# A change to a kernel

A Trainium2 kernel in raw Bass. Each change is traced through the code before it is run; then its result is given, and at the end why.

## The inputs

From the reference program:

~~~python
D_MODEL = 1024
BATCH = 1
SEQ = 256
DEPTH = 2
GRID_W = 64
HEAD_DIM = 128
ATTN_WIDTH = D_MODEL
N_HEADS = ATTN_WIDTH // HEAD_DIM
N_KV_HEADS = 2
GROUP = N_HEADS // N_KV_HEADS
KV_WIDTH = N_KV_HEADS * HEAD_DIM
Q_BLOCK = 128
ROPE_THETA = 10000.0
ROPE_HALF = HEAD_DIM // 2
POOL_WINDOWS = (2, 4, 8, 16)
N_POOL_GROUPS = 4
POOL_WIDTH = D_MODEL // 2
POOL_GROUP_DIM = POOL_WIDTH // N_POOL_GROUPS
IN_COLS = ATTN_WIDTH + 2 * KV_WIDTH + POOL_WIDTH + 2 * D_MODEL
N_PEER_HEADS = 8
PEER_QUERY_DIM = 512
SUBKEY_DIM = PEER_QUERY_DIM // 2
N_KEYS = 128
N_EXPERTS = N_KEYS * N_KEYS
PEER_TOPK = 16
TOKEN_BLOCK = 128
N_ADA = 6
EPS = 1e-6
CTX_LEN = 256
N_HEADS_2 = 16
HEAD_DIM_2 = D_MODEL // N_HEADS_2
D_FF = 2816
N_MIXERS = 2
NA_KH_MAX = 8
NA_KW = 16
NA_QC = 16
NA_KBW = 2 * NA_KW
CONV_W = 3
ROPE_BASE = 10000.0
N_MOD = 9
N_NA_LAYERS = (DEPTH + N_MIXERS - 1) // N_MIXERS
N_CONV_LAYERS = DEPTH // N_MIXERS
DN_ALPHA = (2.0 * DEPTH) ** 0.25
LN_EPS = 1e-6
def setup_inputs(seed=0):
    out = dict(first_inputs(seed))
    for name, value in second_inputs(seed + 1).items():
        if name != "x":
            out[name + "_2"] = value
    return out
def setup_inputs(seed=0):
    import zlib
    import numpy as np
    out = dict(_drawn_inputs(seed))
    spreads = {}
    factors = {'ada_b': 3.935,
     'norm_mix_w': 3.745,
     'q_norm_w': 8.0,
     'k_norm_w': 8.0,
     'pool_scale': 4.09,
     'norm_ffn_w': 2.795,
     'ctx_2': 200.0,
     'ada_b_2': 4.44,
     'na_rpb_2': 64.0,
     'c_ctx_2': 8.0}
    for name, (base, spread) in spreads.items():
        noise = np.random.default_rng([zlib.crc32(name.encode()), seed]).standard_normal(out[name].shape)
        drawn = base * np.exp(spread * noise) if base else spread * noise
        out[name] = jnp.asarray(drawn.astype(out[name].dtype))
    for name, factor in factors.items():
        out[name] = (out[name] * factor).astype(out[name].dtype)
    return out
~~~

## The kernel

This version passes the check below. Parts that the changes do not touch are left out, as marked.

~~~python
from collections import namedtuple
import numpy as np
import concourse.bass as bass
from concourse import mybir
from concourse.alu_op_type import AluOpType as ALU
F32 = mybir.dt.float32
F32R = mybir.dt.float32r
U32 = mybir.dt.uint32
ACT = mybir.ActivationFunctionType
AX = mybir.AxisListType
P = 128
D = 1024
KT = D // P
T = 256
TT = T // P
DEPTH = 2
GRID_W = 64
# ... lines 18 to 22 left out
PEER_HEADS, TOPK, KEYS = 8, 16, 128
LISTS = 2 * PEER_HEADS
QK_HEADS = HEADS + KV_HEADS
HEADS2, HEAD_DIM2 = 16, 64
FF_TILES = 22
ROWS = T // GRID_W
NA_KW = 16
# ... lines 30 to 121 left out
    at, out = 0, {}
# ... lines 123 to 129 left out
    at, out = 0, {}
# ... lines 131 to 142 left out
        self.at = {}
    def __call__(self, name, k=1):
        self.at[name] = self.at.get(name, 0) + k
        return self.at[name]
def build(nc, ctx, stream, columns, tables, x_in, ctx_in, rpb, h_spill, out):
    stages, ring, _ = plan()
    place = {(st.name, k): q for q, (st, k) in ring.items()}
    made = operands_made()
# ... lines 151 to 154 left out
    def sem(name):
        return ctx.enter_context(nc.semaphore(name))
    X = sb("X", [P, KT, T])
    XH = sb("XH", [P, KT, T], F32R)
    XL = sb("XL", [P, KT, T], F32R)
# ... lines 160 to 163 left out
    side = sb("side", [P, 3072])
# ... lines 165 to 169 left out
    HOT = BATCH * P
# ... lines 171 to 173 left out
    HS = side[:, 5 * HOT:5 * HOT + 2 * T].rearrange("p (n w) -> p n w", w=T)
# ... lines 175 to 179 left out
    ident = sb("ident", [P, P])
    iota = sb("iota", [P, P])
    mean_d = sb("mean_d", [P, P])
    head_pick = sb("head_pick", [P, 2 * QK_HEADS - 1])
    eps = sb("eps", [P, 1])
    cs = sb("cs", [P, 3, KT])
    mod1 = sb("mod1", [P, DEPTH, 48])
    mod2 = sb("mod2", [P, DEPTH, 72, 2])
    mod2_flat = mod2[:, :, :, :].rearrange("p l n c -> p (l n c)")
    scale = sb("scale", [P, KT])
    coef = sb("coef", [P, 2, KT])
    view_coef = sb("view_coef", [P, 2, KT])
    routed = sb("routed", [P, 3, T])
    rows = sb("rows", [P, 2 * KT * P // 4])
    GROUPS, GROUP = 4, 32
# ... lines 195 to 201 stand in the diff
    def tiles(at, n, w=T):
        return arena[:, at:at + n * w].rearrange("p (n w) -> p n w", w=w)
    def spread(view, n):
        return view.unsqueeze(1).broadcast_to([P, n, view.shape[-1]])
    def column(name, k=0, n=1):
        at = col_at[name][0]
        return cols[:, at + k:at + k + n]
    gates = arena[:, :].rearrange("p (t j) -> p t j", j=KEYS)
    PROJ, SQ, QW, ROT, ROPED, RMS = 0, 8192, 10752, 13312, 15872, 18432
# ... lines 211 to 214 left out
    MODUL, ATTNO = 12288, 8192
# ... lines 216 to 221 left out
    QT, KTL, VT, KTC, VTC, TMP, VNAT = 16384, 18432, 20480, 22528, 24576, 26624, 28672
    ZSQ = VNAT
# ... lines 224 to 249 left out
    tables_loaded = sem("tables_loaded")
# ... lines 251 to 255 left out
    block_turned = sem("block_turned")
    block_placed = sem("block_placed")
    mod_ready = sem("mod_ready")
# ... lines 259 to 268 stand in the diff
    centred = sem("centred")
    act_fn = sem("act_fn")
    ah_ready = sem("ah_ready")
# ... lines 272 to 294 left out
    sum_copied = [sem(f"sum_copied{i}") for i in range(TT)]
# ... lines 296 to 303 left out
    onehots_ready = sem("onehots_ready")
    unweighted_ready = sem("unweighted_ready")
    weighted_ready = sem("weighted_ready")
# ... lines 307 to 312 stand in the diff
    gate_banks_free = sem("gate_banks_free")
    evacuated = sem("evacuated")
    view_step = sem("view_step")
    view_ready = sem("view_ready")
# ... lines 317 to 320 left out
    SLOTS = 4
    BATCHES = T // BATCH
    block = ctx.enter_context(nc.Block())
# ... lines 324 to 329 stand in the diff
    @block.sync
    def _(sp):
        seen = Seen()
# ... lines 333 to 341 left out
        sp.dma_start(ident[:, :], tables[:, tab_at["ident"][0]:tab_at["ident"][0] + P]).then_inc(prepared, 16)
        sp.dma_start(iota[:, :], tables[:, tab_at["iota"][0]:tab_at["iota"][0] + P]).then_inc(prepared, 16)
        sp.dma_start(X[:, :, :], x_in).then_inc(x_loaded, 16)
        def load_h(l, j):
            sp.dma_start(HV[:, j % 4, :], h_spill[j, :, :]).then_inc(h_loaded[j % 4], 16)
        def load_values(l):
            st = stages[f"expert_v.{l}"]
            sp.wait_ge(onehots_free, 2 + BATCHES * (l + 1))
            for j in range(8):
                if j >= 4:
                    sp.wait_ge(gate_done, KEYS * l + j - 3)
                sp.wait_ge(h_stored[j % 2], 16 * (KEYS // 2 * l + j // 2 + 1))
                load_h(l, j)
                load(st.q + j)
            for n in range(2):
                sp.wait_ge(h_stored[n], 16 * KEYS // 2 * (l + 1))
            with sp.Fori(0, KEYS // 4 - 2) as i:
                for b in range(4):
                    sp.wait_ge(gate_done, KEYS * l + 8 + b - 3 + 4 * i)
# ... lines 361 to 397 left out
        for k in range(0, KT, 2):
            sp.wait_ge(x_done, KT * DEPTH + k + 2)
            sp.dma_start(out[:, k:k + 2, :], X[:, k:k + 2, :]).then_inc(stored, 16)
        sp.wait_ge(stored, 16 * KT // 2)
    @block.gpsimd
    def _(pool):
        pool.memset(mean_d[:, :], 1.0 / D).then_inc(constants_set, 1)
        pool.memset(eps[:, :], EPS).then_inc(constants_set, 1)
# ... lines 406 to 411 left out
        for l in range(DEPTH):
            if l:
                pool.wait_ge(space_free, l)
            pool.dma_start(A(TAB1, 2 * T + P + POOL_GROUPS * T),
                           tables[:, at1:at1 + 2 * T + P + POOL_GROUPS * T]).then_inc(tables_loaded, 16)
            U = stages[f"expert_u.{l}"]
# ... lines 418 to 423 stand in the diff
        for qb in range(TT):
            for r2 in range(2):
                row = 2 * qb + r2
                dst = arena[64 * r2:64 * r2 + 64, BIAS + qb * HEADS2 * T:BIAS + (qb + 1) * HEADS2 * T]
                pool.dma_start(dst.rearrange("p (h r) -> p h r", h=HEADS2),
                               rpb[:, :, (7 - row) * GRID_W:(7 - row + ROWS) * GRID_W]).then_inc(bias_loaded, 16)
        pool.wait_ge(xl_ready, made["ffn.0.0"])
        pool.tensor_scalar(tiles(CTX, KT), tiles(CTX, KT), ALPHA, None, ALU.mult).then_inc(view_ready, 1)
        for n, name in enumerate(("ffn.0.0.x", "qkv", "ffn.0.1", "ffn.1.0", "conv_in", "ffn.1.1")):
            pool.wait_ge(xl_ready, made[name])
            pool.wait_ge(view_coef_ready, n + 1)
            for k in range(KT):
                pool.wait_ge(view_step, KT * n + k + 1)
                pool.tensor_scalar(X[:, k, :], X[:, k, :], view_coef[:, 1, k:k + 1], None, ALU.add)\
                    .then_inc(view_ready, 1)
    @block.scalar
    def _(act):
        seen = Seen()
        steps = Steps()
        raws = {}
        def hi(st, k, i=0, per=0):
            s, q = st.s + k, place[st.name, k]
            for half in range(2):
# ... lines 447 to 450 left out
                act.activation(wh[:, n % 4, :], raw[:, q % 4, HALF * half:HALF * (half + 1)],
                               ACT.Copy).then_inc(hi_ready, 1)
# ... lines 453 to 460 left out
            def step(k, i, per):
                hi(st, k + 1, i, per)
                take(k, i, per)
# ... lines 464 to 482 left out
        def to_arena(at, func=ACT.Copy, scale=1.0):
# ... lines 484 to 487 left out
        def pairs(st, nin, func, hooks=None, then=None, opened=False):
# ... lines 489 to 492 left out
            def first(j, i, body):
# ... lines 494 to 525 left out
        def operand(ks, source, shift=None, pair=first_pair):
            for k in ks:
                act.wait_ge(m_ready, seen("m_ready"))
                if shift is None:
                    act.activation(pair[0][:, k, :], source[:, k, :], ACT.Copy).then_inc(xh_ready, 1)
                else:
                    act.activation(pair[0][:, k, :], source[:, k, :], ACT.Identity, bias=shift(k)).then_inc(xh_ready, 1)
        def squares(view, sq, semaphore, name):
            for k in range(KT):
                if name is not None:
                    act.wait_ge(semaphore, seen(name))
                act.activation(A(sq + k * T, T), view[:, k, :], ACT.Square).then_inc(squares_ready, 1)
        def root(bank, dst):
            act.wait_ge(stat_ready, seen("stat_ready"))
# ... lines 540 to 554 stand in the diff
                act.activation(token_sums[:, 0, HALF * half:HALF * (half + 1)], banks[half][:, :],
                               ACT.Copy).then_inc(sum_copied[0], 1)
        act.wait_ge(prepared, 48)
        act.wait_ge(constants_set, 5)
        for k, name in enumerate(("c", "c_2", "c_ctx")):
            last = act.activation(cs[:, k, :], column(name, 0, KT), ACT.Silu)
# ... lines 561 to 564 left out
        act.activation(vectors[:, :, 2], cs[:, 0, :], ACT.Copy).then_inc(silu_ready, 1)
        def copy_block(n, used):
            act.wait_ge(raw_used, used)
            act.activation(rows[:, (n % 2) * BLOCK:(n % 2 + 1) * BLOCK], banks[6 + n % 2][:, 0:BLOCK],
                           ACT.Copy).then_inc(block_copied, 1)
        def place_block(n, nv, dst):
# ... lines 571 to 573 left out
            act.activation(dst.rearrange("p (g f v) -> p g f v", f=2, v=nv), turned[:, :, :, row:row + nv],
                           ACT.Copy).then_inc(block_placed, 1)
# ... lines 576 to 579 left out
        rms = A(RMS, T)
        modul = tiles(MODUL, KT)
# ... lines 582 to 587 left out
        hi(stages["w_in.0"], 0)
        hi(stages["w_in.0"], 1)
        act.wait_ge(x_loaded, 16)
# ... lines 591 to 597 stand in the diff
            act.wait_ge(group_free, 2 + st.g + QK_HEADS)
            act.activation(tiles(SQ, QK_HEADS), tiles(PROJ, QK_HEADS), ACT.Square).then_inc(head_squares, 1)
            product(st, to_arena(PROJ), 12, 14)
            act.wait_ge(v_transposed, seen("v_transposed"))
            act.activation(A(VN, 512), banks[7][:, :], ACT.Copy).then_inc(v_ready, 1)
            act.wait_ge(head_sums, l + 1)
            act.activation(arena[0:QK_HEADS, RMS:RMS + T], banks[6][0:QK_HEADS, 0:T], ACT.Sqrt,
                           bias=eps[0:QK_HEADS, 0:1]).then_inc(head_rms, 1)
# ... lines 606 to 608 left out
            def exps(h):
# ... lines 610 to 612 left out
                for qb in range(TT):
                    if hh >= 2:
                        act.wait_ge(transposed, hh - 1)
                    act.activation(A(PR + (h % 2) * 512 + qb * T, T), banks[(0, 1, 4, 5)[h % 4]][:, qb * T:(qb + 1) * T],
                                   ACT.Exp, bias=small[:, o + 2 + qb:o + 3 + qb], scale=softmax_scale,
                                   accum_out=small[:, o + 4 + qb:o + 5 + qb]).then_inc(exp_done, 1)
            exps(0)
            exps(1)
            for h in range(HEADS):
# ... lines 622 to 625 left out
                act.activation(A(PT + (h % 2) * 512, 512), banks[2 + h % 2][:, :], ACT.Copy).then_inc(pt_copied, 1)
# ... lines 627 to 629 left out
                act.activation(XH[:, h, :], banks[6 + h % 2][:, 0:T], ACT.Copy).then_inc(xh_ready, 1)
# ... lines 631 to 639 left out
            operand(range(KT), modul)
            def square_tile(k, bank, released):
                act.wait_ge(group_free, released)
                act.activation(arena[:, bass.ds(SQ + k * T, T)].unsqueeze(1), X[:, bass.ds(k, 1), :],
# ... lines 644 to 650 stand in the diff
            for c in range(4):
                if c == 3:
                    hi(U, 0)
                for tt in range(TT):
                    if tt == 0:
# ... lines 656 to 658 left out
                    act.activation(A(SCORES + tt * LISTS * KEYS + c * 512, 512), banks[6 + tt][:, :],
                                   ACT.Copy).then_inc(route_evacuated, 1)
            def row_highs(j, i=0):
                act.wait_ge(gate_done, KEYS * l + j + 1 + 4 * i)
                if j >= 2:
                    act.wait_ge(halves_free, SLOTS + 2 * (V.s + j - 2 + 1) + 8 * i)
                act.activation(AH[:, j % 2, :], AP_[:, j % 2, :], ACT.Copy).then_inc(row_high, 1)
            first, first_block = l * BATCHES, 6 + BLOCKS_PER_LAYER * l
            used = stages[MIXED_ADA[l][0]].r
            for u in range(KEYS):
# ... lines 669 to 674 left out
                if 0 <= b < BATCHES:
                    act.wait_ge(unweighted_ready, first + b + 1)
                    act.wait_ge(onehots_free, first + b + 1)
# ... lines 678 to 683 left out
                if l or u >= 2:
                    act.wait_ge(h_stored[u % 2], 16 * (KEYS // 2 * l + u // 2))
                act.activation(HS[:, u % 2, :], banks[4 + (U.g + u) % 2][:, 0:T], ACT.Gelu).then_inc(group_free, 1)
                b = u - GATES_FROM - 2
                if 0 <= b < BATCHES:
                    act.wait_ge(onehots_free, 2 + first + b + 1)
                    act.activation(A(b * HOT, HOT), banks[b % 2][:, :], ACT.Copy).then_inc(gate_banks_free, 1)
# ... lines 691 to 694 left out
                if n is not None:
                    place_block(first_block + n, *block_home(first_block + n))
                if u in EXP_AT:
                    act.wait_ge(top_shifted, seen("top_shifted"))
                    w = A(CHOICES + 384 * EXP_AT.index(u) + 256, P)
# ... lines 700 to 712 stand in the diff
            hi(stages["ffn.0.0" if l else "w_in.1"], 1)
        ctx_tiles, modul, rms = tiles(CTX, KT), tiles(TMP, KT), A(RMS2, T)
        def shift_of(l, base, side):
            return lambda k: mod2[:, l, base + k:base + k + 1, side]
        shift = lambda k: coef[:, 1, k:k + 1]
        def stream_root(bank, updates):
            if updates:
                act.wait_ge(view_ready, 1 + KT * updates)
            root(bank, rms)
        def layer_norm(updates, func=ACT.Silu):
# ... lines 723 to 732 stand in the diff
            hooks[6 + n] = lambda n=n: operand((2 * n, 2 * n + 1), modul, shift_of(0, 0, 0), second_pair)
        pairs(stages["ffn.0.0"], 2, ACT.Silu, hooks, then=stages["ffn.0.0.x"], opened=True)
        def context_squares():
            seen("stat_ready")
            squares(ctx_tiles, ZSQ, centred, "centred")
# ... lines 738 to 755 left out
        def values(kts):
            for kt in kts:
                for c in range(2):
                    act.wait_ge(v_transposed, seen("v_transposed"))
                    act.activation(A(VNAT + kt * D + c * 512, 512), banks[6 + c][:, :], ACT.Copy).then_inc(v_ready, 1)
# ... lines 761 to 765 left out
        def exps2(h):
# ... lines 767 to 769 left out
            for qb in range(TT):
                if h >= 2:
                    act.wait_ge(transposed, DEPTH * HEADS + 2 * (h - 1))
                act.activation(A(PR2 + (h % 2) * 1024 + qb * 512, 512), banks[4 * (h % 2) + qb][:, :], ACT.Exp,
                               bias=small[:, o + 2 + qb:o + 3 + qb], scale=1.0,
# ... lines 775 to 819 left out
    def _(dve):
        seen = Seen()
        steps = Steps()
        tt_op = dve.tensor_tensor
        MUL, ADD, SUB = ALU.mult, ALU.add, ALU.subtract
        def step(ins):
            ins.then_inc(dve_step, steps.one())
        def settle():
            dve.wait_ge(dve_step, steps.n)
        def lo(st, k, i=0, per=0):
            s, q = st.s + k, place[st.name, k]
            for half in range(2):
                n = 2 * s + half
                dve.wait_ge(hi_ready, n + 1 + 2 * per * i)
                tt_op(wl[:, n % 4, :], raw[:, q % 4, HALF * half:HALF * (half + 1)], wh[:, n % 4, :].bitcast(F32),
                      SUB).then_inc(lo_ready, 1)
# ... lines 836 to 868 left out
        def pairs(st, nin, combine, hooks=None, then=None, opened=False):
# ... lines 870 to 873 left out
            def first(j, i, body):
# ... lines 875 to 917 left out
        def rest(ks, source, shift=None, pair=first_pair):
            for k in ks:
                dve.wait_ge(xh_ready, seen("xh_ready"))
                high = pair[0][:, k, :].bitcast(F32)
                if shift is None:
                    tt_op(pair[1][:, k, :], source[:, k, :], high, SUB).then_inc(xl_ready, 1)
                else:
                    dve.scalar_tensor_tensor(pair[1][:, k, :], source[:, k, :], shift(k), high, ADD,
                                             SUB).then_inc(xl_ready, 1)
        def scaled(ks, src, dst, factor, over=None):
            for k in ks:
# ... lines 929 to 932 left out
                ins.then_inc(m_ready, 1)
        def operand(src, dst, factor, shift, over=None, pair=first_pair):
            scaled((0, 1), src, dst, factor, over)
            for k in range(KT):
                rest((k,), dst, shift, pair)
                if k + 2 < KT:
                    scaled((k + 2,), src, dst, factor, over)
        def invert(rms):
# ... lines 941 to 951 stand in the diff
            if weight is not None:
                step(tt_op(dst, dst, weight, MUL))
                settle()
        def add_bias(l, which, placed):
            dve.wait_ge(block_placed, placed)
            if which == 1:
                step(tt_op(mod1[:, l, :], mod1[:, l, :], column(f"ada_b.{l}", 0, 48), ADD))
# ... lines 959 to 962 left out
        def stream_sum(factor, view, semaphore):
# ... lines 964 to 967 left out
            for k in range(KT):
                if k % 2 == 0:
                    dve.wait_ge(sum_turned, seen("sum_turned"))
                dve.scalar_tensor_tensor(view[:, k, :], turned_sum(k), factor(k), view[:, k, :], MUL,
                                         ADD).then_inc(semaphore, 1)
# ... lines 973 to 978 stand in the diff
            if l == 0:
                add_bias(0, 1, 6)
            shift1, scale1, gate1 = (lambda k, a=a: mod1[:, l, a + k:a + k + 1] for a in (0, 8, 16))
            shift2, _, _ = (lambda k, a=a: mod1[:, l, a + k:a + k + 1] for a in (24, 32, 40))
            modul = tiles(MODUL, KT)
            factor = lambda k: scale[:, k:k + 1]
            if l == 0:
# ... lines 986 to 993 stand in the diff
            dve.wait_ge(tables_loaded, 16 * (l + 1))
            dve.tensor_scalar(A(QW, 8 * T), A(PROJ, 8 * T), column(f"q_norm.{l}"), None, MUL).then_inc(weighted, 1)
            dve.tensor_scalar(A(QW + 8 * T, 2 * T), A(PROJ + 8 * T, 2 * T), column(f"k_norm.{l}"), None,
                              MUL).then_inc(weighted, 1)
# ... lines 998 to 1004 left out
            dve.reciprocal(inverse, inverse).then_inc(head_inverse, 1)
            product(st, None, 16, 17)
            for c in range(5):
                dve.wait_ge(swapped, seen("swapped"))
                tt_op(tiles(SQ + 512 * c, 2), banks[TURN_BANKS[c]][:, :].rearrange("p (n w) -> p n w", w=T),
                      spread(sin1, 2), MUL).then_inc(turned_used, 1)
# ... lines 1011 to 1024 left out
            for c in range(5):
                dve.wait_ge(inverse_spread, 5 * l + c + 1)
                tt_op(A(ROPED + 512 * c, 512), A(ROT + 512 * c, 512), banks[TURN_BANKS[c]][:, :],
                      MUL).then_inc(roped, 1)
# ... lines 1029 to 1063 left out
            for h in range(HEADS):
# ... lines 1065 to 1068 left out
                dve.wait_ge(xh_ready, seen("xh_ready"))
                tt_op(XL[:, h, :], banks[6 + h % 2][:, 0:T], XH[:, h, :].bitcast(F32), SUB).then_inc(xl_ready, 1)
# ... lines 1071 to 1073 left out
            for g in range(POOL_GROUPS):
                dve.tensor_scalar(modul[:, g, :], banks[g // 2][:, (g % 2) * T:(g % 2 + 1) * T],
                                  column(f"pool_scale.{l}", g), None, MUL).then_inc(m_ready, 1)
# ... lines 1077 to 1089 left out
            for b in range(4):
# ... lines 1091 to 1093 left out
                for k in (2 * b, 2 * b + 1):
                    tt_op(modul[:, k, :], tiles(ATTNO, KT)[:, k, :], A(PROJ + (24 + k) * T, T), ADD)\
                        .then_inc(m_ready, 1)
                if b:
                    rest((2 * b - 2, 2 * b - 1), modul)
            rest((KT - 2, KT - 1), modul)
            product(stages[f"w_out.{l}"], residual(lambda k: mod1[:, l, bass.ds(16 + k, 1)]),
# ... lines 1101 to 1108 stand in the diff
            fed = [1]
            def feed():
                lo(U, fed[0])
                fed[0] += 1
            for tt in range(TT):
                RI, RJ, RW = (CHOICES + 384 * tt + P * n for n in range(3))
                scores = tiles(SCORES + tt * LISTS * KEYS, LISTS, KEYS)
# ... lines 1116 to 1200 left out
            for tt in range(TT):
# ... lines 1202 to 1207 left out
                tt_op(w3, w3, small[:, 8:16].unsqueeze(2).broadcast_to([P, PEER_HEADS, TOPK]),
                      MUL).then_inc(choices_ready, 1)
                dve.wait_ge(choices_ready, TT * l + tt + 1)
# ... lines 1211 to 1223 left out
            first = l * BATCHES
            keys = spread(iota[:, :], BATCH)
            for b in range(BATCHES):
                feed()
                if b or l:
                    dve.wait_ge(weighted_ready, first + b)
                tt_op(batch(unweighted), keys, over_tokens(0, b), ALU.is_equal).then_inc(unweighted_ready, 1)
                dve.wait_ge(onehots_free, first + b + 1)
# ... lines 1232 to 1234 left out
            def gated(j, i=0, more=0):
                dve.wait_ge(h_loaded[j % 4], 16 * (KEYS // 4 * l + j // 4 + 1) + 16 * i)
                tt_op(AP_[:, j % 2, :].unsqueeze(2), HV[:, j % 4, :].unsqueeze(2),
                      gates[:, :, bass.ds(j + more, 1)], MUL).then_inc(gate_done, 1)
            def row_lows(j, i=0):
                dve.wait_ge(row_high, KEYS * l + j + 1 + 4 * i)
                if j >= 2:
                    dve.wait_ge(halves_free, SLOTS + 2 * (V.s + j - 2 + 1) + 8 * i)
                tt_op(AL[:, j % 2, :], AP_[:, j % 2, :], AH[:, j % 2, :].bitcast(F32), SUB).then_inc(row_ready, 1)
            if l == 0:
                add_bias(1, 1, 12)
                scale_plus_one(scale[:, :], mod1[:, 1, 8:16], column("norm_mix.1", 0, KT))
# ... lines 1247 to 1252 stand in the diff
            row_lows(0)
            gated(1)
# ... lines 1255 to 1290 stand in the diff
                dve.memset(view_coef[:, 1, :], 0.0).then_inc(view_coef_ready, 1)
            else:
                dve.tensor_scalar(view_coef[:, 1, :], column(bias, 0, KT), ALPHA, None, MUL)\
                    .then_inc(view_coef_ready, 1)
            settle()
        def residual_factor(l, base, side, res):
            step(dve.tensor_scalar(scale[:, :], modulation(l, base, 2, side), res, None, MUL))
            settle()
        def centre(view, tile_wise=True):
            dve.wait_ge(stat_ready, seen("stat_ready"))
            for k in range(KT):
                tt_op(view[:, k, :], view[:, k, :], banks[6][:, 0:T], SUB).then_inc(centred, 1)
            seen("stat_ready")
        def update_view(ks):
            for k in ks:
                dve.scalar_tensor_tensor(X[:, k, :], X[:, k, :], view_coef[:, 0, k:k + 1], rms, MUL, MUL)\
# ... lines 1307 to 1316 stand in the diff
        def pieces(at, src, over, shift, pair):
            out = {}
            for n in range(5):
                def piece(n=n):
                    if n:
                        rest((2 * n - 2, 2 * n - 1), modul, shift, pair)
# ... lines 1323 to 1336 left out
        dve.wait_ge(view_ready, 1)
# ... lines 1338 to 1352 left out
        dve.wait_ge(view_ready, 1 + KT)
# ... lines 1354 to 1373 left out
        def rope2(at, cos, sin, c, n):
# ... lines 1375 to 1378 left out
            tt_op(x, banks[c][:, :].rearrange("p (n w) -> p n w", w=T), spread(sin, 2), MUL).then_inc(turned_used, 1)
            dve.wait_ge(turned_used, 5 * DEPTH + n + 1)
            tt_op(x, x, tiles(TMP, 2), ADD).then_inc(roped, 1)
            dve.wait_ge(roped, 5 * DEPTH + n + 1)
# ... lines 1383 to 1390 left out
        def maxes2(h):
            o = (h % 2) * 8
            for qb in range(TT):
                bank = banks[4 * (h % 2) + qb]
                dve.wait_ge(scores_ready, DEPTH * HEADS + 2 * h + qb + 1)
                step(tt_op(bank[:, 0:T], bank[:, 0:T], A(BIAS + (qb * HEADS2 + h) * T, T), ADD))
            for qb in range(TT):
                dve.wait_ge(dve_step, steps.n - 1)
                step(dve.reduce_max(small[:, o + qb:o + qb + 1], banks[4 * (h % 2) + qb][:, :], AX.X))
            settle()
            dve.tensor_scalar(small[:, o + 2:o + 4], small[:, o:o + 2], -1.0, None, MUL).then_inc(negmax_ready, 1)
        def normalise2(h):
            o = (h % 2) * 8
            dve.wait_ge(exp_done, 2 * (DEPTH * HEADS + h + 1))
            step(dve.reciprocal(small[:, o + 6:o + 8], small[:, o + 4:o + 6]))
            settle()
            for qb in range(TT):
                p = A(PR2 + (h % 2) * 1024 + qb * 512, 512)
                dve.tensor_scalar(p, p, small[:, o + 6 + qb:o + 7 + qb], None, MUL).then_inc(probs_ready, 1)
        maxes2(0)
# ... lines 1411 to 1423 stand in the diff
        def coefficients(l, which, next_l, next_base):
            name = (f"ln_g.{l}.{which}", f"ln_b.{l}.{which}")
            operand_coefficients(next_l, next_base, 0, *name)
            stream_coefficients(*name)
# ... lines 1428 to 1436 stand in the diff
                if after is not None:
                    dve.wait_ge(view_ready, 1 + KT * updates)
# ... lines 1439 to 1442 left out
            dve.wait_ge(view_ready, 1 + KT * updates)
# ... lines 1444 to 1462 left out
        def convolve(k):
# ... lines 1464 to 1472 left out
            tt_op(modul[:, k, :], conv[:, k, :], b_gate[:, k, :], MUL).then_inc(m_ready, 1)
# ... lines 1474 to 1476 left out
        rest((0, 1, 2, 3, 4, 5), modul)
        convolve(KT - 1)
        rest((6, 7), modul)
        dve.wait_ge(view_ready, 1 + 5 * KT)
        residual_factor(1, 24, 0, 1.0)
        coefficients(1, 1, 1, 48)
        product(stages["conv_o"], residual(lambda k: scale[:, bass.ds(k, 1)]), then=stages["ffn.1.1"])
# ... lines 1484 to 1492 stand in the diff
        acts = [0]
        pe.sem_inc(halves_free, SLOTS)
        pe.sem_inc(onehots_free, 2)
        pe.sem_inc(group_free, 2)
        pe.sem_inc(gate_banks_free, 2)
        def three(out, n, a, b, moving_h, moving_l, start, stop, check=False):
            pe.matmul(out, wh[:, n % 4, a:b], moving_h, start=start, stop=False, skip_group_check=check)
            pe.matmul(out, wh[:, n % 4, a:b], moving_l, start=False, stop=False, skip_group_check=check)
            return pe.matmul(out, wl[:, n % 4, a:b], moving_h, start=False, stop=stop, skip_group_check=check)
        def tile(st, k, i, per, out, pair):
            awaited = st.name in made and k == 0 and per == 0
            for half in range(2):
                n = 2 * (st.s + k) + half
                pe.wait_ge(lo_ready, n + 1 + 2 * per * i)
                for kk in range(4):
                    kt = 4 * half + kk
                    if awaited:
                        pe.wait_ge(xl_ready, made[st.name] - KT + kt + 1)
# ... lines 1511 to 1548 left out
        def pairs(st, nin, hooks=None, pair=first_pair, before_acc=None):
# ... lines 1550 to 1553 left out
            def first(j, i, body):
# ... lines 1555 to 1585 left out
        def turn_sum():
            for half in range(2):
                n = seen("sum_copied")
                for tt in range(TT):
                    pe.wait_ge(sum_copied[tt], n)
                for o in range(4 * half, 4 * half + 4):
                    for tt in range(TT):
                        last = pe.transpose(turned_sum(o)[:, tt * P:(tt + 1) * P], token_sums[:, tt, o * P:(o + 1) * P],
                                            ident[:, :])
                    if o % 2:
                        last.then_inc(sum_turned, 1)
        def column_mean(view, bank, semaphore, name):
            for k in range(KT):
                pe.wait_ge(semaphore, seen(name))
                last = pe.matmul(bank[:, 0:T], mean_d[:, :], view[:, k, :], start=k == 0, stop=k == KT - 1)
# ... lines 1601 to 1623 stand in the diff
                pe.wait_ge(block_placed, n - 1)
            for f in range(2):
                last = pe.transpose(banks[2 + n % 2][:, f * P:(f + 1) * P],
                                    rows[:, (n % 2) * BLOCK + f * P:(n % 2) * BLOCK + (f + 1) * P], ident[:, :])
# ... lines 1628 to 1639 left out
            ada_unit(k // KT, k % KT, stages["ada1.0"].q + k)
            if k > KT and k % KT == 1:
                turn_block(k // KT - 1)
# ... lines 1643 to 1649 stand in the diff
            for g in range(KV_HEADS):
                for kt in range(TT):
                    last = pe.transpose(banks[7][:, (g * 2 + kt) * P:(g * 2 + kt + 1) * P],
                                        A(PROJ + (10 + g) * T + kt * P, P), ident[:, :])
# ... lines 1654 to 1699 left out
            for h in range(HEADS):
# ... lines 1701 to 1706 left out
                if h >= 2:
                    pe.wait_ge(xl_ready, made[f"attn_o.{l}"] - HEADS + h - 1)
# ... lines 1709 to 1723 left out
            pe.wait_ge(xl_ready, made[f"pool_o.{l}"])
            for k in range(POOL_GROUPS):
# ... lines 1726 to 1732 stand in the diff
            for c in range(4):
                q = st.q + c
                pe.wait_ge(raw_ready[q % 4], 16 * (q // 4 + 1))
                for tt in range(TT):
                    if c:
                        pe.wait_ge(route_evacuated, 8 * l + 2 * (c - 1) + tt + 1)
# ... lines 1739 to 1744 left out
                    last.then_inc(route_scores if tt == 0 else raw_used, 1)
            U, V = stages[f"expert_u.{l}"], stages[f"expert_v.{l}"]
            first, first_block = l * BATCHES, 6 + BLOCKS_PER_LAYER * l
            def spread_choices(b):
                pe.wait_ge(gate_banks_free, first + b + 1)
                pe.wait_ge(onehots_ready, first + b + 1)
                pe.wait_ge(weighted_ready, first + b + 1)
# ... lines 1752 to 1789 left out
        ctx_tiles, X_ = tiles(CTX, KT), X[:, :, :]
# ... lines 1791 to 1797 left out
            column_mean(ctx_tiles, banks[6], evacuated, "evacuated")
# ... lines 1799 to 1841 left out
        def scores2(h):
            hh = DEPTH * HEADS + h
            part = slice(64 * (h % 2), 64 * (h % 2) + 64)
            for qb in range(TT):
# ... lines 1846 to 1848 left out
                bank = banks[4 * (h % 2) + qb]
# ... lines 1850 to 1864 left out
        pe.wait_ge(roped, 5 * DEPTH + 8)
# ... lines 1866 to 1868 left out
        for h in range(HEADS2):
# ... lines 1870 to 1872 left out
            if h % 2 == 0 and h >= 4:
                pe.wait_ge(xl_ready, made["na_o"] - KT + (h - 4) // 2 + 1)
# ... lines 1875 to 1879 left out
                last = pe.matmul(banks[6 + (h // 2) % 2][part, 0:T], A(VNAT + kt * D + h * HEAD_DIM2, HEAD_DIM2),
                                 A(PT2 + (h % 2) * 1024 + kt * T, T), start=kt == 0, stop=kt == 3)
            last.then_inc(pv_done, 1)
# ... lines 1883 to 1891 stand in the diff
        finish_acc()
        turn_sum()
        stream_norm(evacuated, "evacuated")
        pairs(stages["ffn.1.0"], 2)
        finish_acc()
        turn_sum()
        stream_norm(evacuated, "evacuated")
        product(stages["conv_in"])
        product(stages["conv_o"])
        seen.at["group_free"] = 2 + stages["conv_o"].g
        stream_norm(group_free, "group_free")
# ... lines 1903 to 1909 stand in the diff
    def put(name, value):
        a, w = at[name]
        out[:, a:a + w] = value
    put("ident", np.eye(P, dtype=np.float32))
# ... lines 1914 to 1938 left out
    first = np.clip(qc - NA_KW // 2, 0, GRID_W - NA_KW)
# ... lines 1940 to 1947 left out
def fill_stream(i):
# ... lines 1949 to 1951 left out
        at = stages[name].source
        stream[at:at + len(units)] = units
    for l in range(DEPTH):
# ... lines 1955 to 1966 left out
        for k in range(2):
# ... lines 1968 to 1970 left out
            first = np.where(f == 0, 0, 3 * f - 1)
# ... lines 1972 to 1984 left out
    at, n = column_places()
# ... lines 1986 to 2033 left out
~~~

## The check

Each version is built for the chip and then run in the instruction-level simulator with its race detector on. The run must end, and the outputs must be finite and agree with the reference within bounds. A version can fail by a data race, a semaphore race, a deadlock, NaN or inf, wrong values, a read of memory that it has not written, or a refusal by the build. The simulator fills memory that was never written with NaN and refuses most reads of bytes that still belong to an earlier tile.

## Change 1, to the kernel above

~~~diff
--- before.py
+++ after.py
@@ -195,7 +195,7 @@
     vectors = sb("vectors", [P, KT, GROUP])
     BLOCK = KT * P // GROUPS
     small = sb("small", [P, 64])
-    TOKEN_RMS, TOKEN_INVERSE, UNREAD = 48, 50, 62
+    UNREAD = 62
     banks = [ctx.enter_context(nc.psum_tensor(f"bank{i}", [P, 512], F32)) for i in range(8)]
     def A(at, n):
         return arena[:, at:at + n]
@@ -259,10 +259,6 @@
     squares_ready = sem("squares_ready")
     stat_ready = sem("stat_ready")
     rms_ready = sem("rms_ready")
-    inverse_ready = sem("inverse_ready")
-    rms_spread = sem("rms_spread")
-    kept_spread = sem("kept_spread")
-    rms_copied = sem("rms_copied")
     m_ready = sem("m_ready")
     xh_ready = sem("xh_ready")
     xl_ready = sem("xl_ready")
@@ -307,6 +303,8 @@
     h_stored = [sem(f"h_stored{i}") for i in range(2)]
     h_loaded = [sem(f"h_loaded{i}") for i in range(4)]
     gate_done = sem("gate_done")
+    ctx_staged = [sem(f"ctx_staged{i}") for i in range(2)]
+    ctx_used = sem("ctx_used")
     row_high = sem("row_high")
     row_ready = sem("row_ready")
     onehots_free = sem("onehots_free")
@@ -324,6 +322,10 @@
     BLOCKS_PER_LAYER = MIXED_A // KT
     def after(u):
         return [4 * (u // 5) + u % 5] if u < MIXED_U and u % 5 < 4 else []
+    CTX_FROM = 103
+    def ctx_tile_at(j, late):
+        k, rest = divmod(j - late - CTX_FROM, 3)
+        return k if rest == 0 and 0 <= k < KT else None
     def block_after(u, late):
         n, rest = divmod(u - late - 8, 10)
         return n if rest == 0 and 0 <= n < BLOCKS_PER_LAYER else None
@@ -418,6 +420,12 @@
             for u in range(KEYS):
                 pool.wait_ge(group_free, 2 + U.g + u + 1)
                 pool.dma_start(h_spill[u, :, :], HS[:, u % 2, :]).then_inc(h_stored[u % 2], 16)
+        for n in range(2):
+            pool.wait_ge(h_stored[n], 16 * KEYS // 2 * DEPTH)
+        for k in range(KT):
+            if k >= 2:
+                pool.wait_ge(ctx_used, k - 1)
+            pool.dma_start(HS[:, k % 2, :], ctx_in[:, k, :]).then_inc(ctx_staged[k % 2], 16)
         pool.wait_ge(space_free, DEPTH)
         pool.dma_start(tiles(CTX, KT), ctx_in).then_inc(tables_loaded, 16)
         pool.dma_start(A(TAB2, 4 * T + P + GRID_W), tables[:, at2:at2 + 4 * T + P + GRID_W]).then_inc(tables_loaded, 16)
@@ -540,15 +548,11 @@
             act.activation(dst, bank, ACT.Sqrt, bias=eps[:, 0:1]).then_inc(rms_ready, 1)
         def take_table(func):
             act.activation(small[:, UNREAD:UNREAD + 1], eps[:, 0:1], func)
-        def token_root(bank, func):
-            act.wait_ge(stat_ready, seen("stat_ready"))
-            act.activation(small[:, TOKEN_RMS:TOKEN_RMS + TT], bank[:, 0:TT], ACT.Sqrt, bias=eps[:, 0:1])\
-               .then_inc(rms_ready, 1)
+        def token_root(bank, func, dst, updates=0):
+            if updates:
+                act.wait_ge(view_ready, 1 + KT * updates)
+            root(bank[:, 0:T], dst)
             take_table(func)
-        def keep_spread(bank, dst, updates):
-            act.wait_ge(view_ready, 1 + KT * updates)
-            act.wait_ge(kept_spread, seen("kept_spread"))
-            act.activation(dst, bank[:, 0:T], ACT.Copy).then_inc(rms_copied, 1)
         def copy_sum():
             act.wait_ge(acc_done, seen("acc_done"))
             for half in range(2):
@@ -591,7 +595,7 @@
         for l in range(DEPTH):
             take_table(ACT.Sqrt)
             squares(X, SQ, *((x_done, "x_done") if l else (None, None)))
-            token_root(banks[6], ACT.Sigmoid)
+            token_root(banks[6], ACT.Sigmoid, rms)
             operand(range(KT), modul, lambda k: mod1[:, l, k:k + 1])
             st = stages[f"w_in.{l}"]
             product(st, to_arena(PROJ), 0, 12, opened=True)
@@ -644,7 +648,7 @@
                                ACT.Square).then_inc(squares_ready, 1)
             take_table(ACT.Sqrt)
             product(stages[f"w_out.{l}"], square_tile, then=stages[f"query.{l}"], both=True)
-            token_root(banks[6], ACT.Gelu)
+            token_root(banks[6], ACT.Gelu, rms)
             operand(range(KT), modul, lambda k: mod1[:, l, 24 + k:25 + k])
             product(stages[f"query.{l}"], to_arena(QUERY), opened=True)
             U, V = stages[f"expert_u.{l}"], stages[f"expert_v.{l}"]
@@ -700,13 +704,18 @@
                     act.activation(w, w, ACT.Exp).then_inc(top_exp, 1)
             hi(V, 1)
             row_highs(1)
-            with act.Fori(0, KEYS // 4 - 1) as i:
+            unrolled = CTX_FROM - 1 if l else KEYS - 2
+            with act.Fori(0, unrolled // 4) as i:
                 for j in range(2, 6):
                     hi(V, j, i, 4)
                     row_highs(j, i)
-            for j in (KEYS - 2, KEYS - 1):
+            for j in range(2 + unrolled // 4 * 4, KEYS):
                 hi(V, j)
                 row_highs(j)
+                k = ctx_tile_at(j, 1) if l else None
+                if k is not None:
+                    act.wait_ge(m_ready, seen("m_ready"))
+                    act.activation(XH[:, k, :], HS[:, k % 2, :], ACT.Copy).then_inc(xh_ready, 1)
             hi(stages["ffn.0.0" if l else "w_in.1"], 0)
             if l == 0:
                 copy_sum()
@@ -723,10 +732,7 @@
             seen("stat_ready")
             take_table(ACT.Sqrt)
             squares(X, ZSQ, centred, "centred")
-            token_root(banks[7], func)
-            if updates < 6:
-                keep_spread(banks[0], rms, updates)
-        operand(range(KT), modul, shift_of(0, 0, 1))
+            token_root(banks[7], func, rms, updates)
         hooks = {-1: copy_sum, 0: lambda: squares(X, ZSQ, x_done, "x_done"),
                  4: lambda: stream_root(banks[6][:, 0:T], 0)}
         for n in range(4):
@@ -941,11 +947,6 @@
             dve.wait_ge(rms_ready, seen("rms_ready"))
             step(dve.reciprocal(rms, rms))
             settle()
-        def token_invert():
-            dve.wait_ge(rms_ready, seen("rms_ready"))
-            dve.reciprocal(small[:, TOKEN_INVERSE:TOKEN_INVERSE + TT], small[:, TOKEN_RMS:TOKEN_RMS + TT])\
-               .then_inc(inverse_ready, 1)
-            dve.wait_ge(rms_spread, seen("rms_spread"))
         def scale_plus_one(dst, src, weight=None):
             step(dve.tensor_scalar(dst, src, 1.0, None, ADD))
             settle()
@@ -973,6 +974,22 @@
         def rest_of_head(k):
             dve.wait_ge(xh_ready, seen("xh_ready"))
             tt_op(XL[:, k, :], banks[6 + k % 2][:, 0:T], XH[:, k, :].bitcast(F32), SUB).then_inc(xl_ready, 1)
+        def modulation(l, base, n, side):
+            return mod2[:, l, base + 8 * n:base + 8 * (n + 1), side]
+        def operand_coefficients(l, base, side, weight, bias=None):
+            step(dve.tensor_scalar(coef[:, 0, :], modulation(l, base, 1, side), 1.0, None, ADD))
+            settle()
+            if bias is not None:
+                step(tt_op(coef[:, 1, :], column(bias, 0, KT), coef[:, 0, :], MUL))
+                settle()
+                step(tt_op(coef[:, 1, :], coef[:, 1, :], modulation(l, base, 0, side), ADD))
+            else:
+                step(dve.tensor_copy(coef[:, 1, :], modulation(l, base, 0, side)))
+            if weight is not None:
+                step(tt_op(coef[:, 0, :], coef[:, 0, :], column(weight, 0, KT), MUL))
+            settle()
+        def context_factors():
+            operand_coefficients(0, 0, 1, None)
         dve.wait_ge(prepared, 48)
         X_ = X[:, :, :]
         for l in range(DEPTH):
@@ -986,8 +1003,8 @@
                 scale_plus_one(scale[:, :], mod1[:, l, 8:16], column(f"norm_mix.{l}", 0, KT))
                 lo(stages["w_in.0"], 0)
             lo(stages[f"w_in.{l}"], 1)
-            token_invert()
-            operand(X_, modul, factor, shift1, banks[6][:, T:2 * T])
+            invert(A(RMS, T))
+            operand(X_, modul, factor, shift1, A(RMS, T))
             st = stages[f"w_in.{l}"]
             product(st, None, 0, 12, opened=True)
             dve.wait_ge(group_free, 2 + st.g + QK_HEADS)
@@ -1101,8 +1118,8 @@
                     then=stages[f"query.{l}"])
             lo(stages[f"query.{l}"], 1)
             scale_plus_one(scale[:, :], mod1[:, l, 32:40], column(f"norm_ffn.{l}", 0, KT))
-            token_invert()
-            operand(X_, modul, factor, shift2, banks[6][:, T:2 * T])
+            invert(A(RMS, T))
+            operand(X_, modul, factor, shift2, A(RMS, T))
             product(stages[f"query.{l}"], None, opened=True)
             U, V = stages[f"expert_u.{l}"], stages[f"expert_v.{l}"]
             lo(U, 0)
@@ -1247,6 +1264,7 @@
             else:
                 for n in range(DEPTH):
                     add_bias(n, 2, 30)
+                context_factors()
             dve.wait_ge(gate_banks_free, 2 + BATCHES * (l + 1))
             gated(0)
             lo(V, 0)
@@ -1255,36 +1273,34 @@
             lo(V, 1)
             row_lows(1)
             gated(2)
-            with dve.Fori(0, KEYS // 4 - 1) as i:
+            unrolled = CTX_FROM - 1 if l else KEYS - 2
+            with dve.Fori(0, unrolled // 4) as i:
                 for j in range(2, 6):
                     lo(V, j, i, 4)
                     row_lows(j, i)
                     gated(j + 1, i, 4 * i)
-            lo(V, KEYS - 2)
-            row_lows(KEYS - 2)
-            gated(KEYS - 1)
-            lo(V, KEYS - 1)
-            row_lows(KEYS - 1)
+            for j in range(2 + unrolled // 4 * 4, KEYS):
+                lo(V, j)
+                row_lows(j)
+                if j + 1 < KEYS:
+                    gated(j + 1)
+                k = ctx_tile_at(j, 0) if l else None
+                if k is not None:
+                    dve.wait_ge(ctx_staged[k % 2], 16 * (k // 2 + 1))
+                    staged = HS[:, k % 2, :]
+                    dve.tensor_scalar(staged, staged, coef[:, 0, k:k + 1], coef[:, 1, k:k + 1], MUL, ADD)\
+                       .then_inc(m_ready, 1)
+                k = ctx_tile_at(j, 2) if l else None
+                if k is not None:
+                    dve.wait_ge(xh_ready, seen("xh_ready"))
+                    tt_op(XL[:, k, :], HS[:, k % 2, :], XH[:, k, :].bitcast(F32), SUB).then_inc(xl_ready, 1)
+                    dve.sem_inc(ctx_used, 1)
             lo(stages["ffn.0.0" if l else "w_in.1"], 0)
             dve.sem_inc(space_free, 1)
             if l == 0:
                 stream_sum(lambda k: mod1[:, 0, 40 + k:41 + k], X_, x_done)
         ctx_tiles, modul, rms = tiles(CTX, KT), tiles(TMP, KT), A(RMS2, T)
         factor, shift = (lambda k: coef[:, 0, k:k + 1]), (lambda k: coef[:, 1, k:k + 1])
-        def modulation(l, base, n, side):
-            return mod2[:, l, base + 8 * n:base + 8 * (n + 1), side]
-        def operand_coefficients(l, base, side, weight, bias=None):
-            step(dve.tensor_scalar(coef[:, 0, :], modulation(l, base, 1, side), 1.0, None, ADD))
-            settle()
-            if bias is not None:
-                step(tt_op(coef[:, 1, :], column(bias, 0, KT), coef[:, 0, :], MUL))
-                settle()
-                step(tt_op(coef[:, 1, :], coef[:, 1, :], modulation(l, base, 0, side), ADD))
-            else:
-                step(dve.tensor_copy(coef[:, 1, :], modulation(l, base, 0, side)))
-            if weight is not None:
-                step(tt_op(coef[:, 0, :], coef[:, 0, :], column(weight, 0, KT), MUL))
-            settle()
         def stream_coefficients(weight, bias=None):
             step(dve.tensor_scalar(view_coef[:, 0, :], column(weight, 0, KT), ALPHA, None, MUL))
             if bias is None:
@@ -1307,10 +1323,8 @@
                    .then_inc(view_step, 1)
         def ffn_combine(j, i, body, bank):
             return tt_op(AP_[:, j % 2, :], AG[:, j % 2, :], bank[:, T:2 * T], MUL)
-        operand_coefficients(0, 0, 1, None)
         lo(stages["ffn.0.0"], 1)
         dve.wait_ge(tables_loaded, 64)
-        operand(ctx_tiles, modul, factor, lambda k: mod2[:, 0, k:k + 1, 1])
         seen("stat_ready", 2 * DEPTH + 1)
         def last_experts():
             stream_sum(lambda k: mod1[:, DEPTH - 1, 40 + k:41 + k], X_, x_done)
@@ -1411,13 +1425,13 @@
         maxes2(1)
         normalise2(0)
         for h in range(HEADS2):
+            if h + 2 < HEADS2:
+                maxes2(h + 2)
             if h + 1 < HEADS2:
                 normalise2(h + 1)
             if h % 2 == 0 and h:
                 k = h // 2 - 1
                 rest_of_head(k)
-            if h + 2 < HEADS2:
-                maxes2(h + 2)
         rest_of_head(KT - 1)
         dve.wait_ge(view_ready, 1 + 2 * KT)
         residual_factor(0, 24, 0, 1.0)
@@ -1428,9 +1442,8 @@
         def layer_norm(then):
             centre(X_)
             lo(then, 1)
-            token_invert()
-            operand(X_, modul, factor, shift, banks[7][:, T:2 * T])
-            dve.wait_ge(rms_copied, seen("rms_copied"))
+            invert(rms)
+            operand(X_, modul, factor, shift, rms)
         def ffn(name, l, which, updates, then, after=None):
             def coefficients_after():
                 residual_factor(l, 0 if which == 0 else 48, 0, 0.5)
@@ -1484,9 +1497,9 @@
         layer_norm(stages["ffn.1.1"])
         ffn("ffn.1.1", 1, 2, 6, None)
         centre(X_)
-        token_invert()
+        invert(rms)
         for k in range(KT):
-            tt_op(X[:, k, :], X[:, k, :], banks[7][:, T:2 * T], MUL).then_inc(centred, 1)
+            tt_op(X[:, k, :], X[:, k, :], rms, MUL).then_inc(centred, 1)
     @block.tensor
     def _(pe):
         seen = Seen()
@@ -1601,23 +1614,6 @@
             last.then_inc(stat_ready, 1)
         def mean_square(sq, bank):
             column_mean(tiles(sq, KT), bank, squares_ready, "squares_ready")
-        def token_square(sq, bank, kept=None):
-            for k in range(KT):
-                pe.wait_ge(squares_ready, seen("squares_ready"))
-                for tt in range(TT):
-                    last = pe.matmul(bank[:, tt:tt + 1], A(sq + k * T + tt * P, P), mean_d[:, 0:1],
-                                     start=k == 0 and tt == 0, stop=k == KT - 1 and tt == 1, skip_group_check=True)
-            last.then_inc(stat_ready, 1)
-            pe.wait_ge(inverse_ready, seen("inverse_ready"))
-            spread_over(bank, T, rms_spread)
-            if kept is not None:
-                spread_over(kept, 0, kept_spread)
-        def spread_over(bank, first, done):
-            for tt in range(TT):
-                at = TOKEN_INVERSE + tt
-                last = pe.matmul(bank[:, first + tt * P:first + (tt + 1) * P],
-                                 small[:, at:at + 1].broadcast_to([P, P]), ident[:, :], start=True, stop=True)
-            last.then_inc(done, 1)
         def turn_block(n):
             pe.wait_ge(block_copied, n + 1)
             if n >= 2:
@@ -1643,7 +1639,7 @@
         turn_block(5)
         pe.wait_ge(block_placed, 6)
         for l in range(DEPTH):
-            token_square(SQ, banks[6])
+            mean_square(SQ, banks[6])
             st = stages[f"w_in.{l}"]
             product(st, 0, 14)
             pe.wait_ge(group_free, 2 + st.g + 12)
@@ -1726,7 +1722,7 @@
                 outer(st, k, 0, 0, pool_pair[0][:, k, :], pool_pair[1][:, k, :], k == 0, k == POOL_GROUPS - 1)
             finish_acc()
             product(stages[f"w_out.{l}"])
-            token_square(SQ, banks[6])
+            mean_square(SQ, banks[6])
             product(stages[f"query.{l}"])
             st = stages[f"sub_keys.{l}"]
             pe.wait_ge(group_free, 2 + stages[f"query.{l}"].g + 32)
@@ -1883,9 +1879,9 @@
             if h + 1 < HEADS2:
                 turn_probs2(h + 1)
         product(stages["na_o"])
-        def stream_norm(semaphore, name, kept=banks[0]):
+        def stream_norm(semaphore, name):
             column_mean(X_, banks[6], semaphore, name)
-            token_square(ZSQ, banks[7], kept)
+            mean_square(ZSQ, banks[7])
         seen.at["group_free"] = 2 + stages["na_o"].g
         stream_norm(group_free, "group_free")
         pairs(stages["ffn.0.1"], 2)
@@ -1903,7 +1899,7 @@
         pairs(stages["ffn.1.1"], 2)
         finish_acc()
         turn_sum()
-        stream_norm(evacuated, "evacuated", None)
+        stream_norm(evacuated, "evacuated")
 def shape_tables():
     at, n = table_places()
     out = np.zeros((P, n), np.float32)
~~~

### Trace

1. Hunks in order.
- `TOKEN_RMS`, `TOKEN_INVERSE` go from `small`; `UNREAD = 62` stays.
- Semaphores `inverse_ready`, `rms_spread`, `kept_spread`, `rms_copied` go; `ctx_staged[0..1]` and `ctx_used` are added.
- `CTX_FROM = 103` and `ctx_tile_at` are added.
- gpsimd: eight DMAs of `ctx_in[:, k, :]` into `HS[:, k % 2, :]`, before the unchanged load of `tiles(CTX, KT)`.
- scalar: `token_root` becomes a `root` over `[P, T]`; `keep_spread` goes; the expert_v loop is split at j = 102 for layer 1 with copies to `XH`; the context `operand` goes.
- vector: `token_invert` becomes `invert`; coefficient helpers move up; `context_factors()` runs in layer 1; the split loop scales HS tiles and writes `XL`; the old context `operand` goes; `maxes2(h + 2)` moves first in its loop.
- tensor: `token_square` becomes `mean_square` on banks 6 and 7.

2. Norm path. `mean_square` waits for `squares_ready` eight times and increments `stat_ready` once, as `token_square` did, so that count holds. `mean_d` is a full 128x128 matrix of 1/D, so the product puts the mean square of each token on all partitions: `bank[:, 0:T]` is [128, 256], half a bank. `root` waits `stat_ready`, takes the Sqrt and increments `rms_ready`; `invert` waits `rms_ready`, inverts in place and settles. Every `inverse_ready`, `rms_spread`, `kept_spread` and `rms_copied` wait printed in a hunk goes with its increment. For the layers `RMS` occupies 18432 to 18687, apart from `SQ` (8192 to 10239) and `MODUL` (12288 to 14335). The place of `RMS2` is left out.

3. Does a later norm overwrite `rms` before `update_view` has read it? `token_root(..., updates)` keeps `act.wait_ge(view_ready, 1 + KT * updates)` in front of the write, and pool's `view_ready` follows `view_step`, which the reading instruction increments. The wait closes it.

4. Loop split. Layer 0: unrolled = 126, 126 // 4 = 31 trips, j = 2 to 125, then 126 and 127, as before. Layer 1: unrolled = 102, 25 trips, j = 2 to 101, then 102 to 127. ACT and DVE use the same formula. At the last j, `if j + 1 < KEYS` leaves out `gated(128)`. For j = 102 the static waits have the values that the Fori would have had, for example `gate_done` at 128 + 103. The counts close.

5. Context pipeline, tile 0. DVE at j = 103 waits `ctx_staged[0]` >= 16, scales HS slot 0 and increments `m_ready`. ACT at j = 104 waits `m_ready`, copies to `XH[:, 0, :]`, increments `xh_ready`. DVE at j = 105 waits `xh_ready`, writes `XL[:, 0, :]`. Middle tile k = 4: j = 115, 116, 117. Last, k = 7: 124, 125, 126. All lie inside 102 to 127. The `seen` order matches, since the removed operand was next in the sequence of `m_ready`, `xh_ready` and `xl_ready` as well.

6. Can this hang? Pool needs both `h_stored` at 16 * 64 * 2 = 2048, reached by its own layer-1 stores. For k = 2 it needs `ctx_used` >= 1, given at j = 105; DVE needs tile 2 only at j = 109. ACT at j = 104 needs the `gate_done` and `m_ready` that DVE gave at j = 103. No cycle is found.

7. HS reuse. The first DMA follows completed stores from both slots, which also followed the Gelu writes through `group_free`. Is the second use of a slot safe? After `tt_op(XL[:, k, :], HS[:, k % 2, :], ...)` comes `dve.sem_inc(ctx_used, 1)`, with no wait on that instruction's `xl_ready`. The Trainium skill's page on PSUM states that an increment carried by a sequencer instruction may fire while the earlier engine instruction is still in flight. Pool then does `pool.wait_ge(ctx_used, k - 1)` and writes the same slot: k = 2 writes slot 0, which the subtraction of tile 0 may still be reading. ACT's read is covered by the `xh_ready` wait; DVE's own is not. The older `dve.sem_inc(space_free, 1)` does not have this hole for the gates: `row_lows(127)` waits `row_high`, which follows `gate_done` of row 127. This is a possible race, depending on how `sem_inc` is issued.

8. Coefficients. `context_factors()` follows `add_bias(n, 2, 30)` and fills `coef[:, 0, :]` with scale + 1 and `coef[:, 1, :]` with the shift, ending with `settle()`. The formula x * coef0 + coef1 equals the old factor and shift. Whether `add_bias` settles for `which == 2` is in lines left out.

9. What did the moved operand order for others? The old DVE code had `dve.wait_ge(tables_loaded, 64)` immediately before `operand(ctx_tiles, modul, ...)`. So `xl_ready` reaching `made["ffn.0.0"]` implied that the DMA into CTX had landed. Pool relies on this: `pool.wait_ge(xl_ready, made["ffn.0.0"])`, then `pool.tensor_scalar(tiles(CTX, KT), tiles(CTX, KT), ALPHA, ...)`.
Now the eighth context `xl_ready` comes at j = 126 of the expert loop, out of the HS tiles. The sequence after that is: DVE finishes row 127 and issues `space_free`; pool passes `wait_ge(space_free, DEPTH)`; pool starts the CTX load (`tables_loaded` 32 to 48), the TAB2 load (to 64) and four bias loads; pool then meets its `xl_ready` wait.

10. Is that wait still a barrier for the load? The subtraction for tile 7 at j = 126 depends on `ctx_staged`, not on `tables_loaded`, so the wait can be met before the CTX load has even started. No printed pool line between the CTX `dma_start` and `tensor_scalar` waits on `tables_loaded` or on anything after it; the bias loop only issues DMAs. DVE still has `dve.wait_ge(tables_loaded, 64)`, but nothing that pool awaits before the scaling comes after it: all eight `xl_ready` increments precede that line on DVE.
Pool's in-order queue gives no help: the Trainium skill's page on DMA makes the full completion increment the sign that data has landed, and issuing is not landing. So the DMA write of CTX and pool's in-place read and write of the same arena bytes are unordered, on every schedule. A late landing would also undo the ALPHA factor.

11. Remaining places. `maxes2(h + 2)` now comes before `normalise2(h + 1)`. It uses the `small` slots and banks of parity h % 2, while `normalise2(h + 1)` uses the other parity; slot h's `normalise2(h)` is already issued and needed `exp_done` of h, so ACT's reads of those banks are over. Its `negmax` write touches `small[o + 2:o + 4]`, which `normalise2` does not read. The release for the matmul of h + 2 is in left-out lines. The final `tt_op(X, X, rms, MUL)` has `rms` settled by `invert`.

12. Ranking. The certain fault is the lost order between the CTX load and pool's ALPHA scaling (steps 9 and 10). The `ctx_used` increment (step 7) is met earlier in time but is only possible, and both are unordered accesses to SBUF. The forecast is a data race that the detector reports; wrong ALPHA-scaled context values would be the effect behind it.

Verdict before the run: it fails with a data race (chance of passing: 4 in 100).

### Result

The version failed with a data race.

~~~text
RaceCondition: Single-core race (core 0)
WRITE(side) without proper synchronization with prior op READ(side) which is DVE instruction #2915, but this WRITE is only synchronized with DVE instructions through #2910. The current op is SDMA packets on SWDGE queue 0 (qPoolDynamic) engines 0,1,2,3,4,5,6,7,8,9,10,11,12,13,14,15 (#260 on engine 0).
Prior Instruction I-13737 : DVE TensorTensor wait:S[xh_ready]>=73 out=[dt.float32r@XL_set:[[2048, 128], [1, 256]]] in=[dt.float32@side_set+2560:[[3072, 128], [1, 256]], dt.float32@XH_set:[[2048, 128], [1, 256]]] op=AluOpType.subtract  update:S[xl_ready]++1
Current Instruction I-2706 :  PL DMACopy wait:S[ctx_used]>=1 out=[dt.float32@side_set+2560:[[3072, 128], [1, 256]]] in=[dt.float32@ctx_t_set+512:[[2048, 128], [1, 256]]] queue=qPoolDynamic mode=Copy oob_is_err=True cce_op=AluOpType.bypass single_packet=False ant_dge_precooked=False  update:S[ctx_staged0]+=16
~~~

## Trying a fix

Step 7 found it: DVE #2915 is tile 0's subtraction, and the `ctx_used` increment behind it lets pool's k = 2 DMA overwrite `side` at 2560. Pool must await that subtraction's own `xl_ready`. Steps 9 and 10's CTX load needs `tables_loaded` at 64 before scaling.

~~~diff
--- before.py
+++ after.py
@@ -305,5 +305,4 @@
     gate_done = sem("gate_done")
     ctx_staged = [sem(f"ctx_staged{i}") for i in range(2)]
-    ctx_used = sem("ctx_used")
     row_high = sem("row_high")
     row_ready = sem("row_ready")
@@ -425,5 +424,5 @@
         for k in range(KT):
             if k >= 2:
-                pool.wait_ge(ctx_used, k - 1)
+                pool.wait_ge(xl_ready, made["ffn.0.0"] - KT + k - 1)
             pool.dma_start(HS[:, k % 2, :], ctx_in[:, k, :]).then_inc(ctx_staged[k % 2], 16)
         pool.wait_ge(space_free, DEPTH)
@@ -437,4 +436,5 @@
                                rpb[:, :, (7 - row) * GRID_W:(7 - row + ROWS) * GRID_W]).then_inc(bias_loaded, 16)
         pool.wait_ge(xl_ready, made["ffn.0.0"])
+        pool.wait_ge(tables_loaded, 64)
         pool.tensor_scalar(tiles(CTX, KT), tiles(CTX, KT), ALPHA, None, ALU.mult).then_inc(view_ready, 1)
         for n, name in enumerate(("ffn.0.0.x", "qkv", "ffn.0.1", "ffn.1.0", "conv_in", "ffn.1.1")):
@@ -1295,5 +1295,4 @@
                     dve.wait_ge(xh_ready, seen("xh_ready"))
                     tt_op(XL[:, k, :], HS[:, k % 2, :], XH[:, k, :].bitcast(F32), SUB).then_inc(xl_ready, 1)
-                    dve.sem_inc(ctx_used, 1)
             lo(stages["ffn.0.0" if l else "w_in.1"], 0)
             dve.sem_inc(space_free, 1)
~~~

For k = 2 the new wait asks for the first context `xl_ready`, given when the subtraction at j = 105 completes; tile 2 is needed only at j = 109, so no cycle forms. The full 64 covers both late loads before ALPHA is applied. The risk is in the count taken from `made["ffn.0.0"]`, and in faults that the early stop hid: the reordered `maxes2`, or an arena place of `RMS` or `RMS2` that overlaps something in left-out lines. Chance of passing: 71 in 100.

The patched version passed the check.

The pass shows that the detector reports no race in the run. The new counts rest on `made["ffn.0.0"]`, and the body of `operands_made` is left out. Neither wait was tested alone, and the patched version was not run on a chip. The patch cures both faults and keeps the context pipeline. It gives up the separate `ctx_used` count, and the scaling waits for TAB2 again, as it did through the DVE's wait before change 1. "Pool must await" is too strong: a DVE wait on `xl_ready` before the `sem_inc` would serve too. The older `xl_ready` wait before the scaling no longer orders the CTX load.

## Why change 1 failed

The deciding rule is in the Trainium skill's PSUM page: a sequencer-side increment may fire once earlier engine instructions are dispatched, so it is no completion signal. Before the change no context load used HS, and the spill stores that read it were awaited through `h_stored`. The CTX load had the DVE's wait for 64 ahead of the old context operand; that wait now follows all eight context `xl_ready` increments, so nothing that pool awaits before the scaling says that the data has landed. On a chip the DMA could overwrite HS before it is read, giving wrong `XL`; not run there.

The trace in hindsight. The reported cause was ranked second: the forecast rested on the CTX load of steps 9 and 10, while step 7 had the reported pair, down to tile 0 and k = 2.

Step 12 is false in "is only possible": as printed, nothing orders subtraction and load on any schedule, which also settles step 7's doubt about `sem_inc`. Whether ACT's read raced too, the message does not say.

Steps 9 and 10 name a second fault. The message does not reach it. The patched version does not have it: pool waits `tables_loaded` at 64, which is two layer loads, CTX and TAB2 at 16 each. Its failure alone was not run.

Step 8 on `add_bias` and step 11 on the release for the matmul rested on left-out lines.

To carry over. When a buffer slot is handed back to a DMA, check that the semaphore is incremented by the last engine instruction that reads the slot or a later engine instruction of the same engine, by a drain after it, or by any instruction, on this or another engine, behind an explicit drain or a wait for that instruction's completion, not by a bare `sem_inc` after it. When an operand's source moves, check which waits elsewhere relied on its old source.
